# A change to a kernel

A Trainium2 kernel in Tile for eight cores. Each change is traced through the code before it is run; then its result is given, and at the end why.

## The inputs

From the reference program:

~~~python
D_MODEL = 4096
BATCH = 1
SEQ = 256
DEPTH = 1
GRID_W = 64
CTX_LEN = 256
HEAD_DIM = 128
D_ATT = D_MODEL // 2
N_Q_HEADS = D_ATT // HEAD_DIM
N_KV_HEADS = N_Q_HEADS // 4
Q_PER_KV = N_Q_HEADS // N_KV_HEADS
D_KV = N_KV_HEADS * HEAD_DIM
D_LRU = D_MODEL // 2
LRU_BLOCKS = 16
LRU_BLOCK_DIM = D_LRU // LRU_BLOCKS
CONV_WIDTH = 4
CONV_PAD = (2, 1)
LRU_C = 8.0
ROPE_THETA = 10000.0
Q_BLOCK = 128
D_MIX = D_ATT + D_LRU
D_IN = D_ATT + 2 * D_KV + D_ATT + D_LRU + D_LRU
SPLITS = (D_ATT, D_ATT + D_KV, D_ATT + 2 * D_KV, 2 * D_ATT + 2 * D_KV, 2 * D_ATT + 2 * D_KV + D_LRU)
EPS = 1e-6
kernel_name = "hymba_rglru_gqa_dit_layer"
_drawn_inputs = setup_float32
def setup_float32(seed: int = 0) -> dict:
    key = jax.random.key(0)
    ks = jax.random.split(key, 20)
    f32 = jnp.float32
    nrm = lambda k, shape, s: jax.random.normal(k, shape, f32) * s
    a0 = jax.random.uniform(ks[16], (DEPTH, 2, D_LRU), f32, 0.9, 0.999)
    a_base = a0 ** (1.0 / LRU_C)
    lam = jnp.log(a_base) - jnp.log1p(-a_base)
    return {
        "x": nrm(ks[0], (BATCH, SEQ, D_MODEL), 1.0),
        "c": nrm(ks[1], (BATCH, D_MODEL), 1.0),
        "ctx": nrm(ks[2], (BATCH, CTX_LEN, D_MODEL), 1.0),
        "c_ctx": nrm(ks[3], (D_MODEL,), 1.0),
        "w_ada": nrm(ks[4], (DEPTH, D_MODEL, 3 * D_MODEL), D_MODEL ** -0.5),
        "b_ada": nrm(ks[5], (DEPTH, 3 * D_MODEL), 0.01),
        "norm_w": 1.0 + nrm(ks[6], (DEPTH, D_MODEL), 0.01),
        "w_in": nrm(ks[7], (DEPTH, D_MODEL, D_IN), D_MODEL ** -0.5),
        "q_norm_w": 1.0 + nrm(ks[8], (DEPTH, HEAD_DIM), 0.01),
        "k_norm_w": 1.0 + nrm(ks[9], (DEPTH, HEAD_DIM), 0.01),
        "conv_w": nrm(ks[10], (DEPTH, CONV_WIDTH, D_LRU), CONV_WIDTH ** -0.5),
        "conv_b": nrm(ks[11], (DEPTH, D_LRU), 0.01),
        "lru_wa": nrm(ks[12], (DEPTH, 2, LRU_BLOCKS, LRU_BLOCK_DIM, LRU_BLOCK_DIM), LRU_BLOCK_DIM ** -0.5),
        "lru_ba": nrm(ks[13], (DEPTH, 2, D_LRU), 0.01),
        "lru_wx": nrm(ks[14], (DEPTH, 2, LRU_BLOCKS, LRU_BLOCK_DIM, LRU_BLOCK_DIM), LRU_BLOCK_DIM ** -0.5),
        "lru_bx": nrm(ks[15], (DEPTH, 2, D_LRU), 0.01),
        "lru_lambda": lam,
        "out_norm_att": 1.0 + nrm(ks[17], (DEPTH, D_ATT), 0.01),
        "out_norm_lru": 1.0 + nrm(ks[18], (DEPTH, D_LRU), 0.01),
        "w_out": nrm(ks[19], (DEPTH, D_MIX, D_MODEL), D_MIX ** -0.5),
    }
def setup_float32(seed=0):
    import zlib
    import numpy as np
    out = dict(_drawn_inputs(seed))
    spreads = {}
    factors = {'b_ada': 4.221,
     'norm_w': 8.0,
     'q_norm_w': 8.0,
     'k_norm_w': 8.0,
     'conv_b': 8.0,
     'lru_ba': 64.0,
     'lru_bx': 64.0,
     'out_norm_att': 63.911,
     'out_norm_lru': 63.83}
    for name, (base, spread) in spreads.items():
        noise = np.random.default_rng([zlib.crc32(name.encode()), seed]).standard_normal(out[name].shape)
        drawn = base * np.exp(spread * noise) if base else spread * noise
        out[name] = __import__('jax').numpy.asarray(drawn.astype(out[name].dtype))
    for name, factor in factors.items():
        out[name] = (out[name] * factor).astype(out[name].dtype)
    return out
def setup_inputs():
    return {k: jnp.asarray(v).astype(jnp.bfloat16) for k, v in setup_float32(0).items()}
~~~

## The kernel

This version passes the check below. Parts that the changes do not touch are left out, as marked.

~~~python
import numpy as np
import ml_dtypes
import concourse.bass as bass
from concourse import mybir
from concourse.libnrt import PhysicalAddress, TRN2_NUM_CORES_PER_NODE
from concourse.kernels.custom_comms.operand import DstId, remote_transfer
from concourse.kernels.custom_comms.subchip_allgather import plan
BF = mybir.dt.bfloat16
F32 = mybir.dt.float32
ALU = mybir.AluOpType
ACT = mybir.ActivationFunctionType
AX = mybir.AxisListType
GROUP = [list(range(8))]
MESH = ("core_a", "core_b", "hbm")
def input_shard_spec():
    return {
        "conv_w": (None, None, MESH),
        "conv_b": (None, MESH),
# ... lines 19 to 27 left out
def rope_consts():
    d = np.arange(128)
    f = 10000.0 ** (-(d % 32) / 32.0)
    tok = np.arange(256)
    pos = np.where(d[:, None] < 64, (tok // 64)[None, :], (tok % 64)[None, :])
    ang = pos * f[:, None]
    cs = np.concatenate([np.cos(ang), np.sin(ang)], axis=1).astype(np.float32)
    rot = np.zeros((128, 128), np.float32)
    for m in range(128):
        if (m % 64) < 32:
            rot[m + 32, m] = -1.0
        else:
            rot[m - 32, m] = 1.0
    return cs, rot
def kernel(tc, ins, outs):
    nc = tc.nc
    cs_np, rot_np = rope_consts()
    ident_d = nc.inline_tensor(np.eye(128).astype(ml_dtypes.bfloat16), name="ident_d")
    cs_d = nc.inline_tensor(cs_np, name="cs_d")
# ... lines 47 to 53 stand in the diff
            tc.manual_schedule(engines={mybir.EngineType.PE, mybir.EngineType.SP}):
        loads = []
        def big(out, in_, depth=3):
            i = nc.sync.dma_start(out=out, in_=in_)
            if len(loads) >= depth:
                tc.add_manual_dep(i.ins, loads[-depth].ins.name, SYNC, reason="throttle")
            loads.append(i)
            return i
        wada_t, win_t, wo = {}, {}, {}
        def load_wada(h, q, kind):
            t = sb.tile([128, 8, 256], BF, name="wada", tag="w4", bufs=18)
            big(t[:], w_ada[q * 1024:(q + 1) * 1024, :].rearrange("(k p) c -> p k c", p=128)
                [:, :, bass.ds(pid * 256 + kind * 4096 + h * 2048, 256)])
            wada_t[h, q, kind] = t
        COLS = {"kv": (2048, 128), "q": (0, 256), "xl": (5120, 256), "ga": (3072, 256), "gl": (7168, 256)}
        kv_off = 2048 + (pid % 2) * 512 + (pid // 2) * 128
        w_in_v = w_in.rearrange("(h k p) c -> h p k c", h=2, p=128)
        def load_win(h, names):
            for n in names:
                for g in range(2):
                    off, wd = COLS[n]
                    t = sb.tile([128, 8, wd], BF, name=f"win_{n}{h}{g}", tag="wkv" if wd == 128 else "w4",
                                bufs=4 if wd == 128 else 18)
                    win_t[n, h, g] = t
                    big(t[:], w_in_v[h][:, 8 * g:8 * g + 8, bass.ds(kv_off if n == "kv" else pid * wd + off, wd)])
        def load_wo(c, i):
            t = sb.tile([128, 8, 256], BF, name="wo", tag="w4", bufs=18)
            big(t[:], w_out[i * 1024:(i + 1) * 1024, :].rearrange("(k p) c -> p k c", p=128)[:, :, c * 256:(c + 1) * 256])
            wo[c, i] = t
        xs = sb.tile([128, 4, 512], BF, name="xs", tag="xs")
        for s in range(2):
            for h in range(2):
                src = ins["x" if s == 0 else "ctx"][0].rearrange("(t p) d -> p t d", p=128)
                nc.sync.dma_start(out=xs[:, 2 * s:2 * s + 2, h * 256:(h + 1) * 256],
                                  in_=src[:, :, bass.ds(pid * 256 + h * 2048, 256)])
        crow = sb.tile([64, 128], BF, name="crow")
        nc.scalar.dma_start(out=crow[0:32, :], in_=ins["c"][0].rearrange("(r p) -> r p", p=128))
        nc.scalar.dma_start(out=crow[32:64, :], in_=ins["c_ctx"].rearrange("(r p) -> r p", p=128))
        ident = sb.tile([128, 128], BF, name="ident")
        nc.scalar.dma_start(out=ident[:], in_=ident_d[:])
# ... lines 94 to 113 stand in the diff
        nc.vector.memset(onesf[:], 1.0)
        pw = sb.tile([128, 4], F32, name="pw")
# ... lines 116 to 124 stand in the diff
                cc.remote_dma_broadcast_einops(dst, src, remote_sem=recv, repeat="R p f -> S p R f")
                cc.wait_inc(recv, 16, acquire=[dst])
        def pair_gather(dst, src, stream):
            with tc.collective(replica_groups=GROUP, shared_outs=[dst[:]], sems=2, stream=stream) as cc:
                arrived, passed = cc.sems
                told = cc.remote_sem_update_broadcast(passed).ins
                n = TRN2_NUM_CORES_PER_NODE if plan(2, 0) == plan(2, 1) else 4 * TRN2_NUM_CORES_PER_NODE
                for arm in tc.SwitchCoreId([mybir.EngineType.Pool], n=n):
                    me = plan(2, arm.node_id_4 & 1)[arm.pa.phys]
                    sends = []
                    for w in me.writes:
                        pa = PhysicalAddress.from_phys(w.dst)
                        sends.append(remote_transfer(
                            dst_ids=[DstId(rid=pa.rid, pnc=pa.pnc)], dma_engine_mask=w.engines,
                            remote_sem=arrived.sem, src=src, dst=dst[:, me.rank]))
                    cc.remote_dma_fused(sends)
                cc.wait_inc(arrived, 16, acquire=[dst[:]])
                cc.wait_inc(passed, told.remote_sem_inc(), acquire=[dst[:]])
        def rsqrt(out, in_, scale, eps, n, nm):
            m = sb.tile([128, n], F32, name="ms_" + nm)
            nc.vector.tensor_scalar(out=m[:], in0=in_, scalar1=scale, scalar2=eps, op0=ALU.mult, op1=ALU.add)
            nc.gpsimd.tensor_tensor(out=out, in0=m[:], in1=pw[:, 0:n], op=ALU.pow)
        def split(hi, lo, src):
            nc.vector.tensor_copy(out=hi, in_=src)
            nc.vector.tensor_tensor(out=lo, in0=src, in1=hi, op=ALU.subtract)
        ssq = sb.tile([128, 4], F32, name="ssq")
        junk = sb.tile([128, 512], F32, name="junk", tag="dk")
        for t in range(4):
            nc.scalar.activation(out=junk[:], in_=xs[:, t], func=ACT.Square, accum_out=ssq[:, t:t + 1])
        ssq_all = sb.tile([128, 8, 4], F32, name="ssq_all")
        gather(ssq_all[:], ssq[:], "ssq")
        pt = ps.tile([128, 64], BF, name="pt", tag="m", bufs=2)
        nc.tensor.transpose(pt[:], crow[:], ident[0:64, 0:64])
# ... lines 158 to 160 left out
        nc.scalar.activation(out=cth[:], in_=cT[:], func=ACT.Tanh, scale=0.5)
        nc.vector.scalar_tensor_tensor(out=cth[:], in0=cth[:], scalar=1.0, in1=cT[:], op0=ALU.add, op1=ALU.mult)
# ... lines 163 to 165 left out
        nc.vector.tensor_scalar(out=sch, in0=cv, scalar1=0.5, scalar2=None, op0=ALU.mult)
        nc.vector.scalar_tensor_tensor(out=sc[:, :, 2:4].rearrange("p k s -> p s k"), in0=cv, scalar=0.5, in1=sch,
                                       op0=ALU.mult, op1=ALU.subtract)
# ... lines 169 to 171 left out
        rsqrt(rs[:], ssum[:], 1.0 / 4096, 1e-6, 4, "x")
        rhi = sb.tile([128, 4], BF, name="rhi")
        rlo = sb.tile([128, 4], F32, name="rlo")
        split(rhi[:], rlo[:], rs[:])
        drs = sb.tile([128, 4, 2, 128], BF, name="drs")
        for t in range(4):
            nc.vector.tensor_scalar(out=drs[:, t, 0], in0=ident[:], scalar1=rs[:, t:t + 1], scalar2=None, op0=ALU.mult)
            nc.vector.tensor_scalar(out=drs[:, t, 1], in0=ident[:], scalar1=rlo[:, t:t + 1], scalar2=None, op0=ALU.mult)
        xT = sb.tile([128, 4, 512], F32, name="xT", tag="x8")
        def transpose_x(js):
            for j in js:
                px = ps.tile([128, 512], F32, name="px", tag=("ga", "gl")[j % 2])
                for t in range(4):
                    for e in range(2):
                        nc.tensor.matmul(px[:, t * 128:(t + 1) * 128], lhsT=xs[:, t, j * 128:(j + 1) * 128],
                                         rhs=drs[:, t, e], start=t == 0 and e == 0, stop=e == 1, skip_group_check=True)
                nc.scalar.copy(out=xT[:, j], in_=px[:])
        pr = sb.tile([128, 48], F32, name="pr")
        spn = sb.tile([128, 4], F32, name="spn")
        bg = sb.tile([128, 8], F32, name="bg")
        nh = sb.tile([128, 4], F32, name="nh")
        cwd = sb.tile([128, 8, 128], BF, name="cwd")
        def params():
            pt2 = ps.tile([128, 48], BF, name="pt2", tag="m", bufs=2)
            nc.tensor.transpose(pt2[:, 0:N_PRM], prm[0:N_PRM, :], ident[0:N_PRM, 0:N_PRM])
            nc.vector.tensor_copy(out=pr[:, 0:N_PRM], in_=pt2[:, 0:N_PRM])
        def derived_params():
            lam = pr[:, R_LM:R_LM + 4]
            sp1 = sb.tile([128, 4], F32, name="sp1")
            nc.scalar.activation(out=sp1[:], in_=lam, func=ACT.Abs)
            nc.scalar.activation(out=sp1[:], in_=sp1[:], func=ACT.Exp, scale=-1.0)
            nc.scalar.activation(out=sp1[:], in_=sp1[:], func=ACT.Ln, bias=1.0)
            sp4 = sb.tile([128, 4], F32, name="sp4")
            nc.vector.tensor_scalar(out=sp4[:], in0=lam, scalar1=-1.0, scalar2=0.0, op0=ALU.mult, op1=ALU.max)
            nc.vector.tensor_tensor(out=spn[:], in0=sp1[:], in1=sp4[:], op=ALU.add)
            nc.vector.tensor_scalar(out=spn[:], in0=spn[:], scalar1=-4.0, scalar2=None, op0=ALU.mult)
            nc.vector.tensor_scalar(out=bg[:], in0=pr[:, R_BA:R_BA + 8], scalar1=0.5, scalar2=None, op0=ALU.mult)
            nc.vector.tensor_scalar(out=nh[:], in0=pr[:, R_NA:R_NA + 4], scalar1=0.5, scalar2=None, op0=ALU.mult)
            for i in range(8):
                nc.gpsimd.tensor_scalar(out=cwd[:, i], in0=ident[:], scalar1=pr[:, R_CW + i:R_CW + i + 1], scalar2=1.0,
                                        op0=ALU.mult, op1=ALU.mult)
        hT = {}
        def modulate(h, hooks={}):
            pm = ps.tile([128, 2, 2, 4], F32, name="pm", tag="m", bufs=2)
            first = True
            for q in range(4):
                for kind in range(2):
                    wt = wada_t[h, q, kind]
                    for k in range(8):
                        for jj in range(2):
                            nc.tensor.matmul(pm[:, kind, jj, :], lhsT=wt[:, k, jj * 128:(jj + 1) * 128],
                                             rhs=sc[:, q * 8 + k, :], start=first, stop=(q == 3 and k == 7),
                                             skip_group_check=True)
                            first = False
                if q in hooks:
                    hooks[q]()
            mb = sb.tile([128, 2, 2, 2], F32, name=f"mb{h}")
            for kind in range(2):
                nc.vector.tensor_tensor(
                    out=mb[:, kind], in0=pm[:, kind, :, 0:2],
                    in1=pr[:, 4 * kind + 2 * h:4 * kind + 2 * h + 2].unsqueeze(2).to_broadcast([128, 2, 2]), op=ALU.add)
            nc.vector.tensor_tensor(out=mb[:], in0=mb[:], in1=pm[:, :, :, 2:4], op=ALU.add)
            ma = sb.tile([128, 2, 2], F32, name=f"ma{h}")
            nc.vector.scalar_tensor_tensor(
                out=ma[:], in0=mb[:, 1], scalar=1.0,
                in1=pr[:, R_NW + 2 * h:R_NW + 2 * h + 2].unsqueeze(2).to_broadcast([128, 2, 2]),
                op0=ALU.add, op1=ALU.mult)
            hs = sb.tile([128, 1024], BF, name=f"hs{h}", tag="hs")
            for jj in range(2):
                for s in range(2):
                    o, i = hs[:, jj * 512 + s * 256:jj * 512 + s * 256 + 256], xT[:, 2 * h + jj, s * 256:s * 256 + 256]
                    if s == 0:
                        nc.vector.tensor_scalar(out=o, in0=i, scalar1=ma[:, jj, s:s + 1], scalar2=mb[:, 0, jj, s:s + 1],
                                                op0=ALU.mult, op1=ALU.add)
                    else:
                        nc.scalar.activation(out=o, in_=i, func=ACT.Identity, scale=ma[:, jj, s:s + 1],
                                             bias=mb[:, 0, jj, s:s + 1])
            hT[h] = sb.tile([128, 8, 1032], BF, name=f"hT{h}", tag=f"hT{h}")[:, :, 0:1024]
            gather(hT[h], hs[:], f"h{h}")
# ... lines 251 to 266 stand in the diff
                                             rhs=mv[:, 0:256], start=st and b == 0, stop=sp, skip_group_check=True)
        L = ("gl", "ga")
        modulate(0, {1: params, 2: lambda: transpose_x((0, 1))})
        load_win(0, ("xl", "kv", "q"))
        transpose_x((2, 3))
        derived_params()
# ... lines 273 to 281 stand in the diff
        rot = sb.tile([128, 128], BF, name="rot")
        nc.sync.dma_start(out=rot[:], in_=rot_d[:])
        lw = sb.tile([128, 2, 4, 128], BF, name="lw")
        nc.sync.dma_start(out=lw[:, 0], in_=ins["lru_wa"][0].rearrange("d b i j -> i (d b) j"))
# ... lines 286 to 326 stand in the diff
            ti = sb.tile([128, 512], BF, name="ti", tag="ti", bufs=2)
            nc.scalar.activation(out=ti[:], in_=zx[:], func=ACT.Tanh, scale=0.5, bias=bg[:, 4 + i:5 + i])
            nc.scalar.activation(out=a[:], in_=a[:], func=ACT.Exp, scale=spn[:, i:i + 1], bias=spn[:, i:i + 1])
            g = sb.tile([128, 512], BF, name=f"lg{i}")
            nc.vector.scalar_tensor_tensor(out=g[:], in0=ti[:], scalar=1.0, in1=src, op0=ALU.add, op1=ALU.mult)
# ... lines 332 to 435 stand in the diff
            nc.vector.tensor_scalar(out=nb[:], in0=mx[:], scalar1=sq[:, i:i + 1], scalar2=-1.0, op0=ALU.mult, op1=ALU.mult)
            P = sb.tile([128, 512], BF, name="P", tag="P", bufs=4)
            sm = sb.tile([128, 1], F32, name="sm", tag="sm", bufs=4)
            nc.scalar.activation(out=P[:], in_=pS[i][:], func=ACT.Exp, scale=sq[:, i:i + 1], bias=nb[:], accum_out=sm[:])
            rc = sb.tile([128, 1], F32, name="rc", tag="rc", bufs=4)
# ... lines 441 to 446 stand in the diff
            hd, t = i // 2, i % 2
# ... lines 448 to 472 stand in the diff
                    nc.tensor.matmul(pss[:, t:t + 1], lhsT=sq_b[:, b, t * 128:(t + 1) * 128], rhs=ones[:, 0:1],
                                     start=b == 0, stop=b == 1)
            nc.vector.tensor_copy(out=pay[:, 256:258], in_=pss[:])
            al = mix_all[:, 0 if name == "l" else 1]
            gather(al, pay[:], "mix" + name)
            tot = sb.tile([128, 2], F32, name="tot_" + name)
            nc.vector.reduce_sum(out=tot[:], in_=al[:, :, 256:258].rearrange("p r t -> p t r"), axis=AX.X)
# ... lines 480 to 496 stand in the diff
                for j in range(4):
                    nc.tensor.matmul(pg[:, j], lhsT=wg[q][:, k, j * 128:(j + 1) * 128], rhs=sc[:, q * 4 + k, 0::2],
                                     start=(q == 0 and k == 0 and j == 0), stop=(q == 7 and k == 3), skip_group_check=True)
        gcol = sb.tile([128, 4], F32, name="gcol")
        nc.vector.tensor_tensor(out=gcol[:], in0=pg[:, :, 0], in1=pr[:, R_GT:R_GT + 4], op=ALU.add)
        nc.vector.tensor_tensor(out=gcol[:], in0=gcol[:], in1=pg[:, :, 1], op=ALU.add)
        dg = sb.tile([128, 4, 128], F32, name="dg", tag="dk")
        for j in range(4):
            nc.vector.tensor_scalar(out=dg[:, j], in0=identf[:], scalar1=gcol[:, j:j + 1], scalar2=None, op0=ALU.mult)
        pgb = ps.tile([128, 512], F32, name="pgb", tag="m", bufs=2)
        for j in range(4):
            nc.tensor.matmul(pgb[:, j * 128:(j + 1) * 128], lhsT=onesf[:], rhs=dg[:, j], start=True, stop=True)
        gate = sb.tile([128, 512], F32, name="gate", tag="lb0")
# ... lines 510 to 536 stand in the diff
                gather(oall, ob[:], f"o{c}{t}")
                nc.sync.dma_start(out=out_v[c, t * 128:(t + 1) * 128], in_=oall)
~~~

## The check

Each version is built for the chip and then run in the instruction-level simulator with its race detector on. The run must end, and the outputs must be finite and agree with the reference within bounds. A version can fail by a data race, a semaphore race, a deadlock, NaN or inf, wrong values, a read of memory that it has not written, or a refusal by the build. The simulator fills memory that was never written with NaN and refuses most reads of bytes that still belong to an earlier tile. Tile gives a tile its slot at its first write; tiles of one tag take their slots in the order in which the code first writes them, while other ready work may be reordered; a deadlock over slots is found when the kernel is built.

## Change 1, to the kernel above

~~~diff
--- before.py
+++ after.py
@@ -47,7 +47,7 @@
     rot_d = nc.inline_tensor(rot_np.astype(ml_dtypes.bfloat16), name="rot_d")
     SYNC = mybir.DependencyInfo(mybir.DependencyClass.Sync, mybir.DependencyReason.DATA)
     pid = nc.sync.partition_id()
-    vpid = nc.vector.partition_id()
+    apid = nc.scalar.partition_id()
     w_in, w_ada, w_out = ins["w_in"][0], ins["w_ada"][0], ins["w_out"][0]
     b_ada = ins["b_ada"][0]
     with tc.sbuf_pool(name="sb", bufs=1) as sb, tc.psum_pool(name="ps", bufs=1) as ps, \
@@ -94,20 +94,22 @@
         prm = sb.tile([48, 128], BF, name="prm")
         R_SH, R_SC, R_GT, R_NW, R_QN, R_KN, R_CW, R_CB = 0, 4, 8, 12, 16, 17, 18, 26
         R_BA, R_BX, R_LM, R_NA, R_NL, N_PRM = 28, 32, 36, 40, 42, 44
-        small = []
-        for h in range(2):
-            for row, src in ((R_SH, b_ada[0:4096]), (R_SC, b_ada[4096:8192]), (R_NW, ins["norm_w"][0])):
-                small.append((prm[row + 2 * h:row + 2 * h + 2, :],
-                              src[bass.ds(pid * 256 + h * 2048, 256)].rearrange("(r p) -> r p", p=128)))
-        small.append((prm[R_GT:R_GT + 4, :], b_ada[bass.ds(pid * 512 + 8192, 512)].rearrange("(r p) -> r p", p=128)))
+        nc.scalar.dma_start(
+            out=prm[R_SH:R_SH + 8, :].rearrange("(m r) p -> m r p", r=2),
+            in_=b_ada[0:8192].rearrange("(m y) -> m y", m=4)[:, bass.ds(apid * 256, 256)].rearrange("m (r p) -> m r p", p=128))
+        nc.scalar.dma_start(
+            out=prm[R_NW:R_NW + 4, :].rearrange("(m r) p -> m r p", r=2),
+            in_=ins["norm_w"][0].rearrange("(m y) -> m y", m=2)[:, bass.ds(apid * 256, 256)].rearrange("m (r p) -> m r p", p=128))
+        nc.scalar.dma_start(out=prm[R_GT:R_GT + 4, :],
+                            in_=b_ada[bass.ds(apid * 512 + 8192, 512)].rearrange("(r p) -> r p", p=128))
         for row, key in ((R_QN, "q_norm_w"), (R_KN, "k_norm_w")):
-            small.append((prm[row:row + 1, :], ins[key][:, :]))
-        small.append((prm[R_CW:R_CW + 8, :], ins["conv_w"][0].rearrange("k (b p) -> (k b) p", p=128)))
-        small.append((prm[R_CB:R_CB + 2, :], ins["conv_b"][0].rearrange("(b p) -> b p", p=128)))
+            nc.gpsimd.dma_start(out=prm[row:row + 1, :], in_=ins[key][:, :])
+        nc.gpsimd.dma_start(out=prm[R_CW:R_CW + 8, :], in_=ins["conv_w"][0].rearrange("k (b p) -> (k b) p", p=128))
+        nc.gpsimd.dma_start(out=prm[R_CB:R_CB + 2, :], in_=ins["conv_b"][0].rearrange("(b p) -> b p", p=128))
         for row, key in ((R_BA, "lru_ba"), (R_BX, "lru_bx"), (R_LM, "lru_lambda")):
-            small.append((prm[row:row + 4, :], ins[key][0].rearrange("d (b p) -> (d b) p", p=128)))
+            nc.gpsimd.dma_start(out=prm[row:row + 4, :], in_=ins[key][0].rearrange("d (b p) -> (d b) p", p=128))
         for row, key in ((R_NA, "out_norm_att"), (R_NL, "out_norm_lru")):
-            small.append((prm[row:row + 2, :], ins[key][0].rearrange("(b p) -> b p", p=128)))
+            nc.gpsimd.dma_start(out=prm[row:row + 2, :], in_=ins[key][0].rearrange("(b p) -> b p", p=128))
         ones = sb.tile([128, 128], BF, name="ones")
         nc.vector.memset(ones[:], 1.0)
         onesf = sb.tile([128, 128], F32, name="onesf")
@@ -116,9 +118,6 @@
         nc.vector.memset(pw[:], -0.5)
         for i, (q, kind) in enumerate((q, kind) for q in range(4) for kind in range(2)):
             load_wada(0, q, kind)
-            if i < 4:
-                for o, src in small[4 * i:4 * i + 4]:
-                    nc.sync.dma_start(out=o, in_=src)
         def gather(dst, src, stream):
             with tc.collective(replica_groups=GROUP, shared_outs=[dst], sems=1, stream=stream) as cc:
                 (recv,) = cc.sems
@@ -251,16 +250,16 @@
         acc = {n: ps.tile([128, 512], F32, name="a_" + n, tag=n) for n in ("xl0", "xl1", "kv", "q")}
         def project(h, names, ks=range(16)):
             for k in ks:
+                st, sp = h == 0 and k == 0, h == 1 and k == 15
+                mv = hT[h][:, k // 2, (k % 2) * 512:(k % 2) * 512 + 512]
                 for n in names:
-                    wt = win_t[n, h, k // 8]
-                    st, sp = h == 0 and k == 0, h == 1 and k == 15
-                    mv = hT[h][:, k // 2, (k % 2) * 512:(k % 2) * 512 + 512]
+                    wt = win_t[n[:2] if n[:2] == "xl" else n, h, k // 8]
                     if n == "kv":
                         nc.tensor.matmul(acc[n][:], lhsT=wt[:, k % 8, :], rhs=mv, start=st, stop=sp, skip_group_check=True)
-                    elif n == "xl":
-                        for b in range(2):
-                            nc.tensor.matmul(acc[f"xl{b}"][:], lhsT=wt[:, k % 8, b * 128:(b + 1) * 128], rhs=mv,
-                                             start=st, stop=sp, skip_group_check=True)
+                    elif n in ("xl0", "xl1"):
+                        b = int(n[2])
+                        nc.tensor.matmul(acc[n][:], lhsT=wt[:, k % 8, b * 128:(b + 1) * 128], rhs=mv,
+                                         start=st, stop=sp, skip_group_check=True)
                     else:
                         for b in range(2):
                             nc.tensor.matmul(acc[n][:, b * 256:(b + 1) * 256], lhsT=wt[:, k % 8, b * 128:(b + 1) * 128],
@@ -273,9 +272,7 @@
         for q in range(4):
             for kind in range(2):
                 load_wada(1, q, kind)
-        project(0, ("xl",))
-        project(0, ("kv",))
-        project(0, ("q",))
+        project(0, ("kv", "xl0", "xl1"))
         load_win(0, L)
         cs = sb.tile([128, 2, 256], F32, name="cs")
         nc.sync.dma_start(out=cs[:].rearrange("p a t -> p (a t)"), in_=cs_d[:])
@@ -286,41 +283,37 @@
         nc.sync.dma_start(out=lw[:, 1], in_=ins["lru_wx"][0].rearrange("d b i j -> i (d b) j"))
         identf = sb.tile([128, 128], F32, name="identf")
         nc.gpsimd.tensor_copy(out=identf[:], in_=ident[:])
-        modulate(1)
+        modulate(1, {0: lambda: project(0, ("q",), range(0, 6)), 1: lambda: project(0, ("q",), range(6, 11)),
+                     2: lambda: project(0, ("q",), range(11, 16))})
         acc.update({n: ps.tile([128, 512], F32, name="a_" + n, tag=n) for n in L})
         project(0, L)
-        load_win(1, ("xl", "kv", "q"))
-        project(1, ("xl",))
-        load_win(1, L)
+        load_win(1, ("kv", "xl", "q"))
+        project(1, ("kv",))
+        kvs = sb.tile([128, 512], F32, name="kvs")
+        nc.scalar.copy(out=kvs[:], in_=acc["kv"][:])
+        kv2 = sb.tile([128, 2, 512], F32, name="kv2", tag="x8")
+        pair_gather(kv2, kvs[:], "kv")
         xp = sb.tile([128, 2, 2, 260], BF, name="xp")
         nc.gpsimd.memset(xp[:], 0.0)
         u = sb.tile([128, 2, 768], BF, name="u")
-        for b in range(2):
+        a_t, b_t, th, hst = {}, {}, {}, {}
+        qtr = sb.tile([128, 1], F32, name="qtr")
+        nc.vector.memset(qtr[:], 0.25)
+        def lru_pad(b):
             nc.vector.tensor_copy(out=xp[:, b, :, 2:258], in_=acc[f"xl{b}"][:].rearrange("p (s t) -> p s t", s=2))
-        project(1, ("kv",), range(0, 8))
-        for b in range(2):
+        def lru_conv(b):
             pc = ps.tile([128, 2, 256], F32, name="pc", tag="m", bufs=2)
             for k in range(4):
                 nc.tensor.matmul(pc[:], lhsT=cwd[:, k * 2 + b], rhs=xp[:, b, :, k:k + 256], start=k == 0, stop=k == 3)
             cb = pr[:, R_CB + b:R_CB + b + 1]
             nc.scalar.activation(out=u[:, b, 256:768], in_=pc[:].rearrange("p s t -> p (s t)"), func=ACT.Identity, bias=cb)
             nc.vector.tensor_copy(out=u[:, b, 0:256], in_=u[:, b, 512:768])
-        project(1, ("kv",), range(8, 16))
-        kvs = sb.tile([128, 512], F32, name="kvs")
-        nc.scalar.copy(out=kvs[:], in_=acc["kv"][:])
-        kv2 = sb.tile([128, 2, 512], F32, name="kv2", tag="x8")
-        pair_gather(kv2, kvs[:], "kv")
-        for q in range(4):
-            wg = sb.tile([128, 8, 512], BF, name="wg", tag="w8", bufs=4) if False else None
-        a_t, b_t, th, hst = {}, {}, {}, {}
-        qtr = sb.tile([128, 1], F32, name="qtr")
-        nc.vector.memset(qtr[:], 0.25)
         def lru_gates(b, d):
             src = u[:, b, 0:512] if d == 0 else u[:, b, 256:768]
             i = d * 2 + b
             za = ps.tile([128, 512], F32, name="za", tag="xl0")
             nc.tensor.matmul(za[:], lhsT=lw[:, 0, i], rhs=src, start=True, stop=True)
-            zx = ps.tile([128, 512], F32, name="zx", tag="xl1")
+            zx = ps.tile([128, 512], F32, name="zx", tag="kv")
             nc.tensor.matmul(zx[:], lhsT=lw[:, 1, i], rhs=src, start=True, stop=True)
             a = sb.tile([128, 512], F32, name=f"la{i}", tag=f"la{i}")
             nc.scalar.activation(out=a[:], in_=za[:], func=ACT.Tanh, scale=0.5, bias=bg[:, i:i + 1])
@@ -332,104 +325,111 @@
             a2 = sb.tile([128, 512], F32, name=f"lb{i}", tag=f"lb{i}")
             nc.gpsimd.tensor_tensor(out=a2[:], in0=a[:], in1=a[:], op=ALU.mult)
             a_t[b, d], b_t[b, d], th[b, d] = a, g, a2
-        def lru_scan(b, d):
-            m = th[b, d]
-            nc.scalar.activation(out=m[:], in_=th[b, d][:], func=ACT.Sqrt, scale=-0.25, bias=qtr[:, 0:1])
-            nc.vector.tensor_tensor(out=m[:], in0=m[:], in1=b_t[b, d][:], op=ALU.mult)
-            hh = a_t[b, d]
-            v = slice(None) if d == 0 else slice(None, None, -1)
-            nc.vector.tensor_tensor_scan(out=hh[:, v], data0=a_t[b, d][:, v], data1=m[:, v], initial=0.0,
-                                         op0=ALU.mult, op1=ALU.add)
-            hst[b, d] = hh
+        def lru_scans(b):
+            for d in range(2):
+                m = th[b, d]
+                nc.scalar.activation(out=m[:], in_=th[b, d][:], func=ACT.Sqrt, scale=-0.25, bias=qtr[:, 0:1])
+            for d in range(2):
+                m = th[b, d]
+                nc.vector.tensor_tensor(out=m[:], in0=m[:], in1=b_t[b, d][:], op=ALU.mult)
+                hh = a_t[b, d]
+                v = slice(None) if d == 0 else slice(None, None, -1)
+                nc.vector.tensor_tensor_scan(out=hh[:, v], data0=a_t[b, d][:, v], data1=m[:, v], initial=0.0,
+                                             op0=ALU.mult, op1=ALU.add)
+                hst[b, d] = hh
+        project(1, ("xl0",))
+        load_win(1, L)
+        lru_pad(0)
+        project(1, ("q",), range(0, 10))
+        lru_conv(0)
+        kraw = kv2[:, 0]
+        ksq = sb.tile([128, 512], F32, name="ksq", tag="qt2")
+        nc.scalar.activation(out=ksq[:], in_=kraw, func=ACT.Square)
+        vraw = sb.tile([128, 512], BF, name="vraw")
+        nc.scalar.copy(out=vraw[:], in_=kv2[:, 1])
+        project(1, ("q",), range(10, 16))
         lru_gates(0, 0)
-        project(1, ("q",), range(0, 8))
+        pks = ps.tile([128, 4], F32, name="pks", tag="m", bufs=2)
+        for i in range(4):
+            nc.tensor.matmul(pks[:, i:i + 1], lhsT=ksq[:, i * 128:(i + 1) * 128], rhs=onesf[:, 0:1], start=True, stop=True)
+        rk = sb.tile([128, 4], F32, name="rk")
+        rsqrt(rk[:], pks[:], 1.0 / 128, 1e-6, 4, "k")
+        dk = sb.tile([128, 4, 128], F32, name="dk", tag="dk")
+        for i in range(4):
+            nc.vector.tensor_scalar(out=dk[:, i], in0=identf[:], scalar1=rk[:, i:i + 1], scalar2=None, op0=ALU.mult)
+        project(1, ("xl1",), range(0, 6))
         lru_gates(0, 1)
-        project(1, ("q",), range(8, 16))
-        lru_gates(1, 0)
-        project(1, L, range(0, 2))
-        lru_gates(1, 1)
-        for b in range(2):
-            for d in range(2):
-                lru_scan(b, d)
+        pv = ps.tile([128, 4, 128], BF, name="pv", tag="m", bufs=2)
+        for i in range(4):
+            nc.tensor.transpose(pv[:, i], vraw[:, i * 128:(i + 1) * 128], ident[:])
+        vt = sb.tile([128, 4, 128], BF, name="vt")
+        nc.scalar.copy(out=vt[:], in_=pv[:])
         qw = sb.tile([128, 512], F32, name="qw")
-        nc.vector.tensor_scalar(out=qw[:], in0=acc["q"][:], scalar1=pr[:, R_QN:R_QN + 1], scalar2=None, op0=ALU.mult)
+        nc.scalar.activation(out=qw[:], in_=acc["q"][:], func=ACT.Identity, scale=pr[:, R_QN:R_QN + 1])
         qsq = sb.tile([128, 512], BF, name="qsq")
         nc.scalar.activation(out=qsq[:], in_=acc["q"][:], func=ACT.Square)
         qb = sb.tile([128, 2, 512], BF, name="qb")
         split(qb[:, 0], qb[:, 1], qw[:])
-        project(1, L, range(2, 6))
+        qt1 = qw[:].rearrange("p (h t) -> p h t", h=2)
+        nc.gpsimd.tensor_tensor(out=qt1, in0=qt1, in1=cs[:, 0].unsqueeze(1).to_broadcast([128, 2, 256]), op=ALU.mult)
+        project(1, ("xl1",), range(6, 16))
+        lru_pad(1)
+        prk = ps.tile([128, 512], F32, name="prk", tag="m", bufs=2)
+        for i in range(4):
+            nc.tensor.matmul(prk[:, i * 128:(i + 1) * 128], lhsT=onesf[:], rhs=dk[:, i], start=True, stop=True)
+        kn = sb.tile([128, 512], F32, name="kn", tag="kn")
+        nc.vector.scalar_tensor_tensor(out=kn[:], in0=prk[:], scalar=pr[:, R_KN:R_KN + 1], in1=kraw,
+                                       op0=ALU.mult, op1=ALU.mult)
+        kb = sb.tile([128, 2, 256], BF, name="kb")
+        split(kb[:, 0], kb[:, 1], kn[:, 0:256])
+        project(1, L, range(0, 1))
+        prot = ps.tile([128, 512], F32, name="prot", tag="q")
+        for e in range(2):
+            nc.tensor.matmul(prot[:], lhsT=rot[:], rhs=qb[:, e], start=e == 0, stop=e == 1)
         pqs = ps.tile([128, 4], F32, name="pqs", tag="m", bufs=2)
         for i in range(4):
             nc.tensor.matmul(pqs[:, i:i + 1], lhsT=qsq[:, i * 128:(i + 1) * 128], rhs=ones[:, 0:1], start=True, stop=True)
         sq = sb.tile([128, 4], F32, name="sq")
         rsqrt(sq[:], pqs[:], 1.0, 128e-6, 4, "q")
-        prot = ps.tile([128, 512], F32, name="prot", tag="q")
-        for e in range(2):
-            nc.tensor.matmul(prot[:], lhsT=rot[:], rhs=qb[:, e], start=e == 0, stop=e == 1)
-        qt1 = qw[:].rearrange("p (h t) -> p h t", h=2)
-        nc.gpsimd.tensor_tensor(out=qt1, in0=qw[:].rearrange("p (h t) -> p h t", h=2),
-                                in1=cs[:, 0].unsqueeze(1).to_broadcast([128, 2, 256]), op=ALU.mult)
+        lru_conv(1)
         qt2 = sb.tile([128, 2, 256], F32, name="qt2", tag="qt2")
         nc.vector.tensor_tensor(out=qt2[:], in0=prot[:].rearrange("p (h t) -> p h t", h=2),
                                 in1=cs[:, 1].unsqueeze(1).to_broadcast([128, 2, 256]), op=ALU.mult)
         nc.vector.tensor_tensor(out=qt1, in0=qt1, in1=qt2[:], op=ALU.add)
         qT = sb.tile([128, 2, 512], BF, name="qT")
         split(qT[:, 0], qT[:, 1], qw[:])
-        kraw = kv2[:, 0]
-        ksq = sb.tile([128, 512], F32, name="ksq", tag="qt2")
-        nc.scalar.activation(out=ksq[:], in_=kraw, func=ACT.Square)
-        vraw = sb.tile([128, 512], BF, name="vraw")
-        nc.scalar.copy(out=vraw[:], in_=kv2[:, 1])
-        pks = ps.tile([128, 4], F32, name="pks", tag="m", bufs=2)
-        for i in range(4):
-            nc.tensor.matmul(pks[:, i:i + 1], lhsT=ksq[:, i * 128:(i + 1) * 128], rhs=onesf[:, 0:1], start=True, stop=True)
-        rk = sb.tile([128, 4], F32, name="rk")
-        rsqrt(rk[:], pks[:], 1.0 / 128, 1e-6, 4, "k")
-        dk = sb.tile([128, 4, 128], F32, name="dk", tag="dk")
-        for i in range(4):
-            nc.vector.tensor_scalar(out=dk[:, i], in0=identf[:], scalar1=rk[:, i:i + 1], scalar2=None, op0=ALU.mult)
-        project(1, L, range(6, 10))
-        pv = ps.tile([128, 4, 128], BF, name="pv", tag="m", bufs=2)
-        for i in range(4):
-            nc.tensor.transpose(pv[:, i], vraw[:, i * 128:(i + 1) * 128], ident[:])
-        vt = sb.tile([128, 4, 128], BF, name="vt")
-        nc.scalar.copy(out=vt[:], in_=pv[:])
-        prk = ps.tile([128, 512], F32, name="prk", tag="kv")
-        for i in range(4):
-            nc.tensor.matmul(prk[:, i * 128:(i + 1) * 128], lhsT=onesf[:], rhs=dk[:, i], start=True, stop=True)
-        kn = sb.tile([128, 512], F32, name="kn", tag="kn")
-        nc.vector.scalar_tensor_tensor(out=kn[:], in0=prk[:], scalar=pr[:, R_KN:R_KN + 1], in1=kraw,
-                                       op0=ALU.mult, op1=ALU.mult)
-        kb = sb.tile([128, 2, 256], BF, name="kb")
-        split(kb[:, 0], kb[:, 1], kn[:, 0:256])
-        project(1, L, range(10, 14))
-        prk2 = ps.tile([128, 256], F32, name="prk2", tag="kv")
+        project(1, L, range(1, 3))
+        prk2 = ps.tile([128, 256], F32, name="prk2", tag="m", bufs=2)
         for e in range(2):
             nc.tensor.matmul(prk2[:], lhsT=rot[:], rhs=kb[:, e], start=e == 0, stop=e == 1)
         kt1 = kn[:, 0:256]
-        nc.vector.tensor_tensor(out=kt1, in0=kt1, in1=cs[:, 0], op=ALU.mult)
+        nc.gpsimd.tensor_tensor(out=kt1, in0=kt1, in1=cs[:, 0], op=ALU.mult)
         kt2 = sb.tile([128, 256], F32, name="kt2")
         nc.vector.tensor_tensor(out=kt2[:], in0=prk2[:], in1=cs[:, 1], op=ALU.mult)
         nc.vector.tensor_tensor(out=kt1, in0=kt1, in1=kt2[:], op=ALU.add)
         kT = sb.tile([128, 2, 512], BF, name="kT")
         split(kT[:, 0], kT[:, 1], kn[:])
-        project(1, L, range(14, 16))
+        lru_scans(0)
+        lru_gates(1, 0)
+        project(1, L, range(3, 7))
+        lru_gates(1, 1)
+        project(1, L, range(7, 9))
         wg = []
         for q in range(8):
             t = sb.tile([128, 4, 512], BF, name="wg", tag="w4", bufs=18)
             big(t[:], w_ada[q * 512:(q + 1) * 512, :].rearrange("(k p) c -> p k c", p=128)[:, :, bass.ds(pid * 512 + 8192, 512)])
             wg.append(t)
         for c in range(2):
-            for i in (2, 3, 0, 1):
+            for i in range(4):
                 load_wo(c, i)
         xr = sb.tile([128, 2, 512], BF, name="xr")
         nc.sync.dma_start(out=xr[:], in_=ins["x"][0].rearrange("(t p) d -> p t d", p=128)[:, :, bass.ds(pid * 512, 512)])
         pS, Pb = {}, {}
-        for i in range(4):
-            pS[i] = ps.tile([128, 512], F32, name="pS", tag=("q", "kv", "xl0", "xl1")[i])
+        def scores(i):
+            pS[i] = ps.tile([128, 512], F32, name="pS", tag=("q", "xl1", "kv", "xl0")[i])
             for e, (eq, ek) in enumerate(((0, 0), (0, 1), (1, 0))):
                 nc.tensor.matmul(pS[i][:], lhsT=qT[:, eq, i * 128:(i + 1) * 128], rhs=kT[:, ek], start=e == 0, stop=e == 2)
-        for i in range(4):
+        def softmax(i):
             mx = sb.tile([128, 1], F32, name="mx", tag="mx", bufs=4)
             nc.vector.reduce_max(out=mx[:], in_=pS[i][:], axis=AX.X)
             nb = sb.tile([128, 1], F32, name="nb", tag="nb", bufs=4)
@@ -441,6 +441,12 @@
             nc.vector.reciprocal(out=rc[:], in_=sm[:])
             nc.vector.tensor_scalar(out=P[:], in0=P[:], scalar1=rc[:], scalar2=None, op0=ALU.mult)
             Pb[i] = P
+        for i in range(4):
+            scores(i)
+            softmax(i)
+            if i % 2:
+                project(1, L, range(8 + 2 * i - 1, 8 + 2 * i + 1) if i == 1 else range(11, 16))
+        lru_scans(1)
         PT = sb.tile([128, 2, 4, 256], BF, name="PT", tag="xs")
         po = ps.tile([128, 2, 256], F32, name="po", tag="q")
         for i in range(4):
@@ -448,25 +454,25 @@
             pP = ps.tile([128, 4, 128], BF, name="pP", tag="m", bufs=2)
             for k in range(4):
                 nc.tensor.transpose(pP[:, k], Pb[i][:, k * 128:(k + 1) * 128], ident[:])
-            nc.vector.tensor_copy(out=PT[:, hd, :, t * 128:(t + 1) * 128], in_=pP[:])
+            (nc.vector.tensor_copy if i % 2 else nc.scalar.copy)(out=PT[:, hd, :, t * 128:(t + 1) * 128], in_=pP[:])
             if t == 1 and hd == 1:
                 for h2 in range(2):
                     for k in range(4):
                         nc.tensor.matmul(po[:, h2], lhsT=vt[:, k], rhs=PT[:, h2, k], start=k == 0, stop=k == 3)
-        def silu_gate(name, col):
+        def silu_gate(name):
             o = sb.tile([128, 2, 256], F32, name="sg_" + name)
             t = sb.tile([128, 512], F32, name="st_" + name, tag="qt2")
             nc.scalar.activation(out=t[:], in_=acc[name][:], func=ACT.Tanh, scale=0.5)
             nc.vector.scalar_tensor_tensor(out=o[:].rearrange("p b t -> p (b t)"), in0=t[:], scalar=1.0,
                                            in1=acc[name][:], op0=ALU.add, op1=ALU.mult)
-            nc.gpsimd.tensor_tensor(out=o[:], in0=o[:], in1=nh[:, col:col + 2].unsqueeze(2).to_broadcast([128, 2, 256]),
-                                    op=ALU.mult)
             return o
         mix_all = sb.tile([128, 2, 8, 258], F32, name="mix_all", tag="hT0")
-        def finish_mix(val, sq_b, gate, name):
+        def finish_mix(val, sq_b, gate, name, col):
             pay = sb.tile([128, 258], F32, name="pay_" + name)
-            nc.vector.tensor_tensor(out=pay[:, 0:256].bitcast(BF).rearrange("p (b t) -> p b t", b=2), in0=val, in1=gate[:],
-                                    op=ALU.mult)
+            mix = pay[:, 0:256].bitcast(BF).rearrange("p (b t) -> p b t", b=2)
+            for b in range(2):
+                nc.vector.scalar_tensor_tensor(out=mix[:, b], in0=val[:, b], scalar=nh[:, col + b:col + b + 1],
+                                               in1=gate[:, b], op0=ALU.mult, op1=ALU.mult)
             pss = ps.tile([128, 2], F32, name="pss", tag="m", bufs=2)
             for t in range(2):
                 for b in range(2):
@@ -480,17 +486,17 @@
             r = sb.tile([128, 2], F32, name="rs_" + name)
             rsqrt(r[:], tot[:], 1.0 / 2048, 1e-6, 2, name)
             return al[:, :, 0:256].bitcast(BF), r
-        gl = silu_gate("gl", 2)
+        ga = silu_gate("ga")
+        asq = sb.tile([128, 2, 256], BF, name="asq")
+        nc.scalar.activation(out=asq[:], in_=po[:], func=ACT.Square)
+        a_all, rs_a = finish_mix(po[:], asq, ga, "a", 0)
+        gl = silu_gate("gl")
         lru = sb.tile([128, 2, 256], F32, name="lru")
         for b in range(2):
             nc.vector.tensor_tensor(out=lru[:, b], in0=hst[b, 0][:, 256:512], in1=hst[b, 1][:, 0:256], op=ALU.add)
         lsq = sb.tile([128, 2, 256], BF, name="lsq")
         nc.scalar.activation(out=lsq[:], in_=lru[:], func=ACT.Square)
-        l_all, rs_l = finish_mix(lru[:], lsq, gl, "l")
-        ga = silu_gate("ga", 0)
-        asq = sb.tile([128, 2, 256], BF, name="asq")
-        nc.scalar.activation(out=asq[:], in_=po[:], func=ACT.Square)
-        a_all, rs_a = finish_mix(po[:], asq, ga, "a")
+        l_all, rs_l = finish_mix(lru[:], lsq, gl, "l", 2)
         pg = ps.tile([128, 4, 2], F32, name="pg", tag="m", bufs=2)
         for q in range(8):
             for k in range(4):
@@ -510,27 +516,29 @@
         nc.scalar.copy(out=gate[:], in_=pgb[:])
         o_all = sb.tile([128, 4, 8, 256], BF, name="o_all", tag="hT1")
         out_v = outs[0][0].rearrange("t (r c d) -> c t r d", r=8, c=2)
-        pl = [ps.tile([128, 2, 256], F32, name=f"pl{c}", tag=("gl", "ga")[c]) for c in range(2)]
-        pa = [ps.tile([128, 2, 256], F32, name=f"pa{c}", tag=("kv", "xl0")[c]) for c in range(2)]
         def out_mm(dst, al, c, t, base):
             for r in range(8):
                 for b in range(2):
                     k = base + r * 2 + b
-                    nc.tensor.matmul(dst[:, t], lhsT=al[:, r, b * 256 + t * 128:b * 256 + (t + 1) * 128],
-                                     rhs=wo[c, k // 8][:, k % 8, :], start=(t == 0 and r == 0 and b == 0),
+                    nc.tensor.matmul(dst[:], lhsT=al[:, r, b * 256 + t * 128:b * 256 + (t + 1) * 128],
+                                     rhs=wo[c, k // 8][:, k % 8, :], start=(r == 0 and b == 0),
                                      stop=(r == 7 and b == 1), skip_group_check=True)
+        tags = iter(("gl", "ga", "kv", "xl0", "xl1", "q", "gl", "ga"))
         for c in range(2):
             base_t = sb.tile([128, 2, 256], F32, name=f"base{c}", tag=f"lb{1 + c}")
+            gc = gate[:, c * 256:(c + 1) * 256]
             for t in range(2):
-                out_mm(pl[c], l_all, c, t, 16)
-                nc.vector.scalar_tensor_tensor(out=base_t[:, t], in0=pl[c][:, t], scalar=rs_l[:, t:t + 1],
-                                               in1=gate[:, c * 256:(c + 1) * 256], op0=ALU.mult, op1=ALU.mult)
-                nc.vector.tensor_tensor(out=base_t[:, t], in0=base_t[:, t], in1=xr[:, t, c * 256:(c + 1) * 256], op=ALU.add)
+                pa = ps.tile([128, 256], F32, name="pa", tag=next(tags))
+                out_mm(pa, a_all, c, t, 0)
+                nc.vector.scalar_tensor_tensor(out=base_t[:, t], in0=pa[:], scalar=rs_a[:, t:t + 1], in1=gc,
+                                               op0=ALU.mult, op1=ALU.mult)
+                nc.gpsimd.tensor_tensor(out=base_t[:, t], in0=base_t[:, t], in1=xr[:, t, c * 256:(c + 1) * 256], op=ALU.add)
             for t in range(2):
-                out_mm(pa[c], a_all, c, t, 0)
+                pl = ps.tile([128, 256], F32, name="pl", tag=next(tags))
+                out_mm(pl, l_all, c, t, 16)
                 o1 = sb.tile([128, 256], F32, name="o1", tag="o1", bufs=2)
-                nc.vector.scalar_tensor_tensor(out=o1[:], in0=pa[c][:, t], scalar=rs_a[:, t:t + 1],
-                                               in1=gate[:, c * 256:(c + 1) * 256], op0=ALU.mult, op1=ALU.mult)
+                nc.vector.scalar_tensor_tensor(out=o1[:], in0=pl[:], scalar=rs_l[:, t:t + 1], in1=gc,
+                                               op0=ALU.mult, op1=ALU.mult)
                 ob = sb.tile([128, 256], BF, name=f"ob{c}{t}")
                 nc.vector.tensor_tensor(out=ob[:], in0=o1[:], in1=base_t[:, t], op=ALU.add)
                 oall = o_all[:, c * 2 + t]
~~~

### Trace

1. The hunks, in order.
 - `apid` on the scalar queue replaces `vpid`.
 - The `prm` loads move from SP to scalar and gpsimd DMAs; two of them use a split partition view.
 - `project` takes `xl0` and `xl1` separately.
 - `project(0, ("q",))` moves into hooks of `modulate(1)`.
 - KV projection and `pair_gather` move earlier; `zx` moves from bank tag `xl1` to `kv`.
 - LRU, q and k work is interleaved; `prk` and `prk2` move to tag `m`.
 - Scores take `q, xl1, kv, xl0`; `wo` loads take order 0..3.
 - `nh` moves from `silu_gate` into `finish_mix`; the attention mix goes first.
 - Output tiles become one per (c, t), with tags drawn from an iterator.

2. Do the parameter rows match? `b_ada[0:8192]` with m=4 has y=2048, so m=0..3 starts at 0, 2048, 4096, 6144, each plus `apid * 256`. Row 2m+r gives R_SH 0..3 and R_SC 4..7, as the old h loop did. `norm_w` with m=2 gives rows 12..15. The gate fills 8..11 and the gpsimd loads fill 16..43, so all 44 rows are named. The new loads convert no dtype.

3. Is the destination view `prm[R_SH:R_SH + 8, :].rearrange("(m r) p -> m r p", r=2)` sound? Written out, its steps are two rows × 4, one row × 2, one element × 128. The Trainium skill's page on DMA warns that a non-leading dim stepping whole partitions mis-addresses: r=1 would land 256 bytes along the same partition, leaving rows 1, 3, 5, 7 unwritten. Against that, the two outer dims tile one uniform run: 2·row = 2 × row. They name exactly partitions 0..7 in order and collapse to row × 8, unlike the page's `p k f` example, which cannot collapse. Whether the collapse happens before lowering is not printed. The source cannot collapse (2048 × 4, 128 × 2), but its order of elements is the same. This place stays a real risk.

4. Are the weights complete and correctly keyed? `n[:2]` maps `xl0` and `xl1` to `win_t["xl", ...]`, and `b = int(n[2])` picks the half. For q, h=0 runs 0–5, 6–10, 11–15 and h=1 runs 0–9, 10–15. For xl1, h=1 runs 0–5, 6–15. For L, h=1 runs 0, 1–2, 3–6, 7–8, then i=1 gives `range(9, 11)` and i=3 gives 11–15. Each k appears once, and k=0 of h=0 starts each bank.

5. Can tag `w4` (18 slots) lock SP against PE? Wada0 takes 8, xl and q of half 0 take 4, wada1 takes 8: total 20, needing two wada0 slots, which `modulate(0)` frees. L of half 0 reaches 24. xl and q of half 1 reach 28, needing the first 10: wada0 and xl of half 0, both used by then. L of half 1 reaches 32, needing four more released; q of half 0 and wada1 are consumed in `modulate(1)` and its hooks. `wg` reaches 40, needing 22 tiles released, the last two by `project(0, L)`. `wo` reaches 48, needing 30 tiles released, the last two by `range(7, 9)`. PE reaches that without any `wg`, `wo` or `xr`, so SP waits and PE does not. `wkv` holds exactly 4.

6. Do the PSUM banks hand over in order? The tags are ga, gl, xl0, xl1, kv, q and two of m: eight banks.
 - kv: accumulator, read by `kvs`; four `zx`; `pS[2]`; an output tile. The first `zx` follows `project(1, ("kv",))`.
 - xl0: accumulator, read by `lru_pad(0)`; four `za`; `pS[3]`; an output tile.
 - xl1: accumulator, read by `lru_pad(1)`, then `pS[1]` and an output tile; no `zx` touches it now.
 - q: accumulator, `prot`, `pS[0]`, `po`, an output tile. `qw` and `qsq` read the accumulator before `prot`.

7. Does tag `m` close a cycle in PE order? The sequence is pc(0), pks, pv, prk, pqs, pc(1), prk2, pP. `prk` takes the slot of `pks`, whose reader is the rsqrt multiply, and `dk` comes from that same chain. `pc(1)` needs `prk` read by `kn`, which needs only `kraw` and `pr`. `prk2` needs `kb`, made from `kn`. Every reader depends on earlier PE work, and in `modulate(1)` the hooks use no m tile while `pm` is open.

8. Are the new SBUF reuses ordered? `ksq` now precedes `qt2` in tag `qt2`, and `pks` consumes it first. `kv2` replaces `xT` in `x8` after `modulate(1)` has read it, with `shared_outs` in the collective. `kb` is split from `kn` before the gpsimd write of `kt1`, and `qb` from `qw` before `qt1`; these are tracked hazards. The scan tiles lb1 and lb2 are read by `lru_scans(1)` before `base_t`.

9. Are operands legal? The gpsimd `tensor_tensor` calls on the added lines touch `qw`, `cs`, `kn`, `base_t` and `xr`, all SBUF. Vector ops with PSUM have one such tensor: `prk` with `kraw`, `po` with `gate`, `pa` with `gc`. A per-partition `scale` on the ScalarE is the form described for ACTIVATE.

10. Does the gating arithmetic survive? Before, `o` carried nh; now `val * nh * gate` applies it once per b. Columns 0..1 serve a, 2..3 serve l, matching R_NA and R_NL. The half from tanh remains in `nh`. `mix_all` slots stay 0 for l and 1 for a.

11. Does the output loop pair banks and norms? For c=0, pa takes gl and ga, pl takes kv and xl0; for c=1, pa takes xl1 and q, pl takes gl and ga again. Eight names for eight draws. `a_all` uses base 0 (`wo` 0, 1) with `rs_a`; `l_all` uses base 16 (`wo` 2, 3) with `rs_l`. Each tile has one start at r=0, b=0, so no group clears another's bits in a shared bank.

12. Does the early `pair_gather` hang peers? Its sends read `kvs`, and `kv2` takes the slot of `xT`; `xp`'s memset on gpsimd may sit behind its wait, but the peer's send needs nothing from `xp`. It closes.

13. Weighing: scheduling, banks, slots and arithmetic close. The riskiest new access is the split-partition `prm` store; its steps 2·row and row describe one contiguous run of partitions 0..7, which carries it if treated as that run. If applied literally on the chip's terms, odd rows would stay unwritten and be read by the `pt2` transpose. The forecast leans to a pass with that reservation.

Verdict before the run: it passes the check (chance of passing: 66 in 100).

### Result

The version read memory that it had not written, or went out of bounds.

~~~text
concourse.bass_interp.WorkerFailure: Worker process crashed during simulation: 2 (exit code 1), 3 (exit code 1), 4 (exit code 1), 5 (exit code 1), 6 (exit code 1), 7 (exit code 1), 8 (exit code 1)
Worker 2 raised ValueError: prm_116: access pattern [[256, 4], [1, 256]] at element offset 0, with 2-byte elements, spans bytes [0, 512) of each partition, counted from the tensor's first byte there, but the tensor's bytes there are [0, 256). On trn2 a run past the end does not wrap into the next partition: it lands on whatever is allocated after the tensor in the same one. Keep the access inside the tensor, or allocate one tensor that covers the whole range
(The other workers' errors are in this exception's `raised`, and on stderr.)
~~~

## Trying a fix

Step 3 found it. The message's `[[256, 4], [1, 256]]` is the `R_SH` view of `prm` with r and p merged: 512 bytes against a row of 256. The `R_NW` store has the same slip. Each m needs its own store of two whole rows.

~~~diff
--- before.py
+++ after.py
@@ -95,10 +95,8 @@
         R_SH, R_SC, R_GT, R_NW, R_QN, R_KN, R_CW, R_CB = 0, 4, 8, 12, 16, 17, 18, 26
         R_BA, R_BX, R_LM, R_NA, R_NL, N_PRM = 28, 32, 36, 40, 42, 44
-        nc.scalar.dma_start(
-            out=prm[R_SH:R_SH + 8, :].rearrange("(m r) p -> m r p", r=2),
-            in_=b_ada[0:8192].rearrange("(m y) -> m y", m=4)[:, bass.ds(apid * 256, 256)].rearrange("m (r p) -> m r p", p=128))
-        nc.scalar.dma_start(
-            out=prm[R_NW:R_NW + 4, :].rearrange("(m r) p -> m r p", r=2),
-            in_=ins["norm_w"][0].rearrange("(m y) -> m y", m=2)[:, bass.ds(apid * 256, 256)].rearrange("m (r p) -> m r p", p=128))
+        for row, src, cnt in ((R_SH, b_ada, 4), (R_NW, ins["norm_w"][0], 2)):
+            for m in range(cnt):
+                nc.scalar.dma_start(out=prm[row + 2 * m:row + 2 * m + 2, :],
+                                    in_=src[bass.ds(apid * 256 + m * 2048, 256)].rearrange("(r p) -> r p", p=128))
         nc.scalar.dma_start(out=prm[R_GT:R_GT + 4, :],
                             in_=b_ada[bass.ds(apid * 512 + 8192, 512)].rearrange("(r p) -> r p", p=128))
~~~

Each of six stores now names two rows through dim 0 and 128 elements within a row, so none passes 256 bytes. Starts 0, 2048, 4096 and 6144 plus `apid * 256` fill rows 0 to 7; two `norm_w` starts fill 12 to 15. No tile is added. The added risk is four more scalar DMAs with register offsets; the larger one is a fault in the reordered banks or collectives that the early stop hid. Chance of passing: 77 in 100.

The patched version passed the check.

The run confirms that splitting the two stores removes the reported overrun, and that the reordered banks and collectives pass the check with it; it tests no hunk alone and was not made on a chip. The patch cures the fault and gives up the merging of these loads: six scalar DMAs stand where the change had two. "Each m needs its own store" is too strong: one store per row would do too.

## Why change 1 failed

The deciding rule is in the message, and the Trainium skill's DMA page agrees: only dim 0 selects partitions, and later dims run along one partition into whatever lies after the tensor.

Before the change each store named plain consecutive rows, for example `prm[row + 2 * h:row + 2 * h + 2, :]`, so dim 0 alone chose the partitions.

By that page a chip would be harmed: the odd rows of both stores stay unwritten and neighbouring bytes are overwritten.

The trace in hindsight. Step 3 held the cause and let it go. It stated the mis-addressing rule, then answered that the outer dims "collapse to row × 8", a flat-index argument which that rule rejects, since a later dim never moves to another partition. It also overlooked that r and p are equally contiguous, which is the fold that the message prints. The source's r and p fold the same way, which "The source cannot collapse" passed over by looking at the outer dims alone. Checking the 256-element run against the 128 columns of `prm` would have shown the overrun from the printed shapes.

Step 2 counted "all 44 rows are named", which is not the same as written. Step 13 gave the correct consequence only as a reservation and forecast a pass.

Step 8 also errs: with `i = d * 2 + b`, `lb2` belongs to b=0, d=1, and `lru_scans(0)` reads it; of the two, only `lb1` is read by `lru_scans(1)`. That changes no conclusion.

Step 12 errs if it means that the memset of `xp` on gpsimd may sit behind the gather's `cc.wait_inc`. By default `cc.wait_inc` only declares that the semaphore will gain a count and holds no engine; this core's later accesses of `kv2`, the buffer in `acquire=`, wait for it. Its conclusion stands.

The patched version changed the `prm` stores and nothing else, and it passed, so no second fault showed in the check.

To carry over. When DMAs are merged by splitting the partition axis of an SBUF tile into two dims, take partitions from dim 0 alone and compare the remaining dims' span with one row's bytes, whatever the flat indices would give.
